# A change to a kernel

A Trainium2 kernel in raw Bass. Each change is traced through the code before it is run; then its result is given, and at the end why.

## The inputs

From the reference program:

~~~python
D_MODEL = 1024
BATCH = 1
SEQ = 512
DEPTH = 2
GDN_HEADS = 8
GDN_HEAD_DIM = 64
GDN_WIDTH = GDN_HEADS * GDN_HEAD_DIM
GDN_CONV = 4
GDN_CHUNK = 64
MLA_HEADS = 8
MLA_Q_RANK = 256
MLA_KV_RANK = 128
MLA_NOPE = 64
MLA_ROPE = 32
MLA_QK = MLA_NOPE + MLA_ROPE
MLA_V = 64
MLA_WIDTH = MLA_HEADS * MLA_V
ROPE_THETA = 10000.0
Q_BLOCK = 128
NEG_INF = -1e30
IN_SPLITS = (GDN_WIDTH, GDN_WIDTH, GDN_WIDTH, GDN_WIDTH, GDN_HEADS, GDN_HEADS, MLA_Q_RANK, MLA_KV_RANK, MLA_ROPE)
IN_COLS = sum(IN_SPLITS)
MIX_WIDTH = GDN_WIDTH + MLA_WIDTH
RWKV_HEADS = 16
RWKV_HEAD_DIM = 64
DECAY_LORA = 64
AAA_LORA = 64
GATE_LORA = 160
RWKV_GN_EPS = 64e-5
D_FF = 4 * D_MODEL
EPS = 1e-6
kernel_name = "hybrid_gdn_mla_rwkv7_adaln"
~~~

The reference program's inputs, by name, type and shape:

~~~text
x: float32 [1, 512, 1024]
c: float32 [1, 1024]
positions: int32 [1, 512]
w_mod: float32 [2, 1024, 6144]
b_mod: float32 [2, 6144]
w_in0: float32 [1, 1024, 2480]
gdn_conv_w: float32 [1, 4, 1536]
gdn_a_log: float32 [1, 8]
gdn_dt_bias: float32 [1, 8]
gdn_norm_gain: float32 [1, 64]
mla_q_norm_gain: float32 [1, 256]
mla_kv_norm_gain: float32 [1, 128]
mla_w_uq: float32 [1, 256, 768]
mla_w_ukv: float32 [1, 128, 1024]
mla_q_head_gain: float32 [1, 96]
mla_k_head_gain: float32 [1, 96]
w_out0: float32 [1, 1024, 1024]
rwkv_mu: float32 [1, 6, 1024]
rwkv_w_r: float32 [1, 1024, 1024]
rwkv_w_k: float32 [1, 1024, 1024]
rwkv_w_v: float32 [1, 1024, 1024]
rwkv_w_o: float32 [1, 1024, 1024]
rwkv_w0: float32 [1, 1024]
rwkv_w1: float32 [1, 1024, 64]
rwkv_w2: float32 [1, 64, 1024]
rwkv_a0: float32 [1, 1024]
rwkv_a1: float32 [1, 1024, 64]
rwkv_a2: float32 [1, 64, 1024]
rwkv_g1: float32 [1, 1024, 160]
rwkv_g2: float32 [1, 160, 1024]
rwkv_k_k: float32 [1, 1024]
rwkv_k_a: float32 [1, 1024]
rwkv_r_k: float32 [1, 16, 64]
rwkv_ln_gain: float32 [1, 1024]
rwkv_ln_bias: float32 [1, 1024]
w_up: float32 [2, 1024, 4096]
w_down: float32 [2, 4096, 1024]
~~~

## The kernel

This version passes the check below. Parts that the changes do not touch are left out, as marked.

~~~python
from contextlib import ExitStack
import concourse.bass as bass
from concourse import mybir
F32 = mybir.dt.float32
I32 = mybir.dt.int32
ALU = mybir.AluOpType
ACT = mybir.ActivationFunctionType
AX = mybir.AxisListType
P = 128
S = 512
D = 1024
KT = D // P
TT = S // P
C = 64
NCH = S // C
FF = 4096
FT = FF // P
GDN_W = 512
GDN_PAIRS = 4
RWKV_PAIRS = 8
HALVES = (slice(0, C), slice(C, P))
GATE_COL = 2048
DQ_COL, DKV_COL, KROPE_COL = 2064, 2320, 2448
REST = 2480 - GATE_COL
QK = 96
NOPE, ROPE, HALF = 64, 32, 16
LEVELS = 6
EPS, L2_EPS, GN_EPS = 1e-6, 1e-12, 64e-5
DECAY = 0.6065306597126334
LN_TABLE = "natural_log"
SUM_SLOTS = {False: [9], True: [3, 5, 6, 8]}
FILLS = [1] * 14
PREPS = {False: [2, 2, 2, 2, 2, 2, 2, 3, 3, 3, 3, 3, 3, 3], True: [1, 1, 0, 0, 1, 2, 1, 1, 1, 1, 2, 2, 2, 2]}
CONST_COLS = {}
_at = 0
for _name, _n in (("ident", P), ("ones", P), ("blk", P), ("istack", C), ("strictT", C), ("inclT", C),
                  ("level", LEVELS * C), ("level1T", C), ("causal", P), ("reset", S), ("invfreq", HALF),
# ... lines 38 to 40 left out
NCONST = _at
# ... lines 42 to 45 left out
def build(nc, I, out):
    with ExitStack() as ctx:
        def sb(name, shape, dt=F32):
            return ctx.enter_context(nc.sbuf_tensor(name, shape, dt))
        def sem(name):
            return ctx.enter_context(nc.semaphore(name))
        PS = ctx.enter_context(nc.psum_tensor("PS", [P, 8, S], F32))
        cst = sb("cst", [P, NCONST])
        def cc(name):
            at, n = CONST_COLS[name]
            return cst[:, at:at + n]
# ... lines 57 to 59 left out
        def level(n):
            return cc("level")[:, (n - 1) * C:n * C]
        def over_chunks(mask, n=NCH):
            return mask.unsqueeze(1).broadcast_to([P, n, C])
        def chunks(x):
            return x.rearrange("p (c t) -> p c t", c=NCH)
        def tokens(x):
            return x.rearrange("p c t -> p (c t)")
        def bank(j):
            return PS[:, j, :].rearrange("p (c t) -> p c t", c=NCH)
        def blocks2(j):
            return PS[:, j:j + 2, :].rearrange("p b (c t) -> p (b c) t", c=4)
        xT = sb("xT", [P, KT, S])
        hT = sb("hT", [P, KT, S])
        bmodT = sb("bmodT", [P, 96])
        t1T = sb("t1T", [P, T1_ROWS])
        t2T = sb("t2T", [P, T2_ROWS])
        modT = sb("modT", [P, 48])
        cond = sb("cond", [P, KT])
        cond_t = sb("cond_t", [P, 2, KT])
        sq = sb("sq", [P, 2, S])
        rs = sb("rs", [P, 2, S])
        ones1 = sb("ones1", [P, 1])
        ARENA = 40400
        arena = sb("arena", [P, ARENA])
        cursor = [0]
        def region(*shape):
            n = 1
            for x in shape:
                n *= x
            a = arena[:, cursor[0]:cursor[0] + n]
            cursor[0] += n
            assert cursor[0] <= ARENA, (cursor[0], shape)
            if len(shape) == 2:
                a = a.rearrange("p (a b) -> p a b", a=shape[0])
            if len(shape) == 3:
                a = a.rearrange("p (a b c) -> p a b c", a=shape[0], b=shape[1])
            return a
# ... lines 98 to 104 left out
        cursor[0] = 0
        mix0 = region(KT, S)
        pw = region(4, KT, P)
        EARLY_AT = cursor[0]
# ... lines 109 to 111 left out
        RB = [region(NCH, C) for _ in range(2)]
# ... lines 113 to 119 left out
        GROW_AT = cursor[0]
        ktok = [region(NCH, C) for _ in range(2)]
        RK = [region(NCH, C) for _ in range(2)]
        BROW_AT = cursor[0]
# ... lines 124 to 127 left out
        PAIR_END = cursor[0]
        Grow, Brow = (arena[:, at:at + GDN_PAIRS * S].rearrange("p (a b) -> p a b", a=GDN_PAIRS)
                      for at in (GROW_AT, BROW_AT))
        Gp = region(S)
        cb = region(3, S + 3)
        gcol, bcol, glast = region(NCH), region(NCH), region(NCH)
        gatew = region(KT, 16)
        mwring2 = region(2, KT, P)
        MACC2_AT = cursor[0]
        macc2 = region(4 * D)
        rA, rE, rB = tokens(AKs)[0:8], tokens(AKV)[0:8], tokens(WTs)[0:8]
        cursor[0] = PAIR_END
        xr, xk = region(KT, S), region(KT, S)
        lora = region(4, S)
        lw = pw[:, 3].rearrange("p k f -> p (k f)")[:, 0:4 * P].rearrange("p (a b) -> p a b", a=4)
        xv = mix0
        xx = arena[:, EARLY_AT:EARLY_AT + KT * S].rearrange("p (k s) -> p k s", k=KT)
        lw1 = arena[:, EARLY_AT + KT * S:EARLY_AT + KT * S + KT * 288].rearrange("p (k f) -> p k f", k=KT)
        cursor[0] = KT * S
        mlaw = region(KT, 416)
        assert cursor[0] <= EARLY_AT
        uq = region(2, 768)
        ukv = region(D)
# ... lines 151 to 162 left out
        prob = region(TT, S)
        probT = region(TT, S)
        negm, den, rden = region(TT), region(TT), region(TT)
        ropet = [x.rearrange("p a b -> p (a b)").rearrange("p (r t h d) -> p r t h d", r=4, t=TT, h=8)
                 for x in (prob, probT)]
        WRING_AT = cursor[0]
        assert cursor[0] <= MACC2_AT
        cursor[0] = 0
        hid = region(FT, S)
        MLP_AT = cursor[0]
        mwring1 = region(2, KT, 256)
        macc1 = region(6 * D)
        assert cursor[0] <= WRING_AT
        cursor[0] = WRING_AT
        wring = region(2, KT, 256)
        assert cursor[0] <= MACC2_AT
        cursor[0] = MLP_AT
        xout = region(2, D)
        tabs_landed, x_landed, cst_landed = sem("tabs_landed"), sem("x_landed"), sem("cst_landed")
        tabs_T, tabs_ready, x_T, x_ready = sem("tabs_T"), sem("tabs_ready"), sem("x_T"), sem("x_ready")
        cond_tanh, cond_ready = sem("cond_tanh"), sem("cond_ready")
        mw_landed = [sem("mw0_landed"), sem("mw1_landed")]
        pmw_landed = [sem("pmw0_landed"), sem("pmw1_landed")]
        lw1_landed = sem("lw1_landed")
        mw_used = sem("mw_used")
        macc_ready, mod_summed, mod_ready = sem("macc_ready"), sem("mod_summed"), sem("mod_ready")
        vec, act_, pool_ = sem("vec_steps"), sem("act_steps"), sem("pool_steps")
        sq_ready, sq_used, rstd_ready, h_ready = (
            sem("sq_ready"), sem("sq_used"), sem("rstd_ready"), sem("h_ready"))
        w_landed = [sem("w0_landed"), sem("w1_landed")]
        w_used, tile_out, tile_taken = sem("w_used"), sem("tile_out"), sem("tile_taken")
        gw_landed, rows_out, rows_t, rows_e, rows_l, rows_done, rows_bc, gates_ready = (
            sem("gw_landed"), sem("rows_out"), sem("rows_t"), sem("rows_e"), sem("rows_l"), sem("rows_done"),
            sem("rows_bc"), sem("gates_ready"))
        pw_landed = [sem(f"pw{j}_landed") for j in range(4)]
        lw_landed, low_out, proj_out, proj_act, proj_vec = (
# ... lines 199 to 229 left out
        class Steps:
            def __init__(self, eng, sem_):
                self.eng, self.sem, self.n, self.off = eng, sem_, 0, 0
            def __call__(self, ins):
                self.n += 1
                ins.then_inc(self.sem, 1)
                self.eng.wait_ge(self.sem, self.off + self.n)
            def tell(self, ins, sem_, value):
                ins.then_inc(sem_, 1)
                self.eng.wait_ge(sem_, value)
            def loop(self, count, steps, body):
                start = self.n
                with self.eng.Fori(0, count) as i:
                    self.off = i * steps
                    body(i)
                assert self.n - start == steps, f"the loop has {self.n - start} steps"
                self.off, self.n = 0, start + count * steps
        small8 = sb("small8", [8, 4])
        posT = sb("posT", [P, TT])
        gate_cols = sb("gate_cols", [P, KT])
        tmp_r = sq
        one = cc("eps")[:, 3:4]
        BLK = {"o0": 0, "up0": 4, "down0": 20, "o1": 36, "up1": 40, "down1": 56}
        TIL = {"o0": 0, "up0": 8, "down0": 40, "o1": 48, "up1": 56, "down1": 88}
        X_DONE = [None, 4 + 8, 4 + 48, 4 + 56]
        SHIFT, SCALE, GATE = (0, 24), (8, 32), (16, 40)
        def rotate(do, eng, a, x):
            tt = eng.tensor_tensor
            flat = x.rearrange("p t h d -> p (t h) d")
            do(tt(flat, flat, ssh[:, a].unsqueeze(2).broadcast_to([P, TT * 8, QK]), ALU.mult))
            do(tt(flat, flat, gains[:, a].unsqueeze(1).broadcast_to([P, TT * 8, QK]), ALU.mult))
            x1, x2 = x[:, :, :, NOPE:NOPE + HALF], x[:, :, :, NOPE + HALF:QK]
            cos, sin = (trig[:, :, b].unsqueeze(2).broadcast_to([P, TT, 8, HALF]) for b in range(2))
            for r, (y, f) in enumerate(((x1, cos), (x2, sin), (x2, cos), (x1, sin))):
                do(tt(ropet[a][:, r], y, f, ALU.mult))
            do(tt(x1, ropet[a][:, 0], ropet[a][:, 1], ALU.subtract))
            do(tt(x2, ropet[a][:, 2], ropet[a][:, 3], ALU.add))
        block = ctx.enter_context(nc.Block())
        @block.sync
        def _(sp):
            sp.dma_start(cst[:], I["const"][:, :]).then_inc(cst_landed, 16)
            def table(dst, src):
                sp.dma_start(dst, src).then_inc(tabs_landed, 16)
# ... lines 273 to 289 left out
            with sp.Fori(0, 4) as i:
                for s in range(2):
                    sp.wait_ge(mw_used, i * 2 + s + 1)
                    sp.dma_start(mwring[:, s], wm[:, :, bass.ds(i * 512 + s * 256, 256)]).then_inc(mw_landed[s], 16)
            win = I["w_in0"][0].rearrange("(k p) n -> p k n", p=P)
            sp.wait_ge(mod_ready, 1)
            sp.wait_ge(x_ready, KT)
            sp.dma_start(gatew, win[:, :, GATE_COL:GATE_COL + 16]).then_inc(gw_landed, 16)
# ... lines 298 to 308 left out
            def stream(name, wv, rows):
                b = BLK[name]
                n = wv.shape[2] // 256 * rows
                per = 2 * rows
                with sp.Fori(0, n // per) as i:
                    for s in range(per):
                        sp.wait_ge(w_used, i * per + b + s + 1)
                        r, col = s % rows, s // rows
                        sp.dma_start(wring[:, s % 2],
                                     wv[:, r * KT:(r + 1) * KT, bass.ds(i * 512 + col * 256, 256)]
                                     ).then_inc(w_landed[s % 2], 16)
            def view(w):
                return w.rearrange("(k p) n -> p k n", p=P)
            sp.wait_ge(macc_ready, 2)
            stream("o0", view(I["w_out0"][0]), 1)
            stream("up0", view(I["w_up"][0]), 1)
            stream("down0", view(I["w_down"][0]), 4)
            sp.wait_ge(tile_taken, 4 + 48)
            for name, a, n in (("rwkv_w1", 0, 64), ("rwkv_a1", 64, 64), ("rwkv_g1", 128, 160)):
                sp.dma_start(lw1[:, :, a:a + n], view(I[name][0])).then_inc(lw1_landed, 16)
            wp = [view(I[n][0]) for n in ("rwkv_w_r", "rwkv_w_k", "rwkv_w_v")]
            with sp.Fori(0, RWKV_PAIRS) as i:
                for j in range(3):
# ... lines 332 to 347 left out
        def _(pe):
            def mm(o, l, r, first=True, last=True):
                return pe.matmul(o, l, r, start=first, stop=last)
            def heads(o, l, r, c, first=True, last=True):
                for h in HALVES:
                    m = mm(o[h, c], l[h, c], r[h, c], first, last)
                return m
            def turned(o, src, by=None):
                for c in range(NCH):
                    for h in HALVES:
                        m = mm(o[h, c], src[h, c], istack[h] if by is None else by[h, c])
                return m
# ... lines 360 to 366 left out
            for k in range(KT):
                if k >= 2:
                    pe.wait_ge(x_ready, k - 1)
                for t in range(TT):
                    m = pe.transpose(PS[:, 4 + k % 2, t * P:(t + 1) * P], xtok[:, t, k * P:(k + 1) * P], ident)
                m.then_inc(x_T, 1)
            def mod_sums(acc, n, phase):
                pe.wait_ge(macc_ready, phase + 1)
                for j in range(n):
                    m = mm(PS[:, 7, j:j + 1], acc[:, j * P:(j + 1) * P], ones1[:])
                m.then_inc(mod_summed, 1)
            def norm_sums(idx):
                for k in range(KT):
                    pe.wait_ge(sq_ready, idx * KT + k + 1)
                    m = mm(PS[:, 6, :], ones, sq[:, k % 2], k == 0, k == KT - 1)
                    m.then_inc(sq_used, 1)
            norm_sums(0)
            mod_sums(macc, 16, 0)
            pe.wait_ge(gw_landed, 16)
            for j in range(2):
# ... lines 387 to 390 left out
            def projection(pair, j, src, landed, taken):
                for k in range(KT):
                    if k == 0:
                        pe.wait_ge(pw_landed[j], landed)
                        if taken is not None:
                            pe.wait_ge(proj_act, taken)
                    m = mm(PS[:, 6 + j % 2, :], pw[:, j, k], src[:, k], k == 0, k == KT - 1)
                    if k == KT - 1:
                        m.then_inc(proj_out, 1)
                    yield
# ... lines 401 to 413 left out
            def decayed(n, rw):
                pe.wait_ge(r1_ready, n)
                pe.wait_ge(fm_ready, 12 + (n - GDN_PAIRS) * 3 if rw else n * 3)
                for j, k in enumerate((S2, S3) if rw else (kf,)):
                    for c in range(NCH):
                        m = heads(blocks2(2 * j), chunks(k), R1.rearrange("p c a t -> p c (a t)"), c)
                m.then_inc(a_out, 1)
            def outputs(n, rw):
                k = n % 2
                pe.wait_ge(us_ready, 7 * n)
                pe.wait_ge(query_ready, n)
                for c in range(NCH):
                    for h in HALVES:
                        o = bank(4)[h, c]
                        mm(o, Hs[h, c], chunks(query_k[k])[h, c], True, False)
                        m = mm(o, U[h, c], RB[k][h, c], False, not rw)
                        if rw:
                            m = mm(o, Vs[k][h, c], RK[k][h, c], False, True)
                m.then_inc(y_out, 1)
            def post_sum(value, j, b):
                pe.wait_ge(post_sq, value)
                mm(PS[:, b, :], blk, sq[:, j]).then_inc(post_ss, 1)
# ... lines 436 to 506 left out
            def second_half(m, base, rw, count, fill):
# ... lines 508 to 531 left out
                if coming:
# ... lines 533 to 535 left out
                    turned(bank(2), chunks(vf)).then_inc(vs_out, 1)
                    turned(bank(3), chunks(S2 if rw else tmp), dgate if rw else None).then_inc(btok_out, 1)
                    fill(1)
                    if rw:
# ... lines 540 to 565 left out
                    def fill(k, source=early):
                        for _ in range(k):
                            next(source, None)
# ... lines 569 to 573 left out
            def gdn_sums(i):
                pe.wait_ge(head_sq, i * 2 + 2)
                for j in range(2):
                    m = mm(PS[:, 4 + j, :], blk, sq[:, j])
                m.then_inc(head_ss, 1)
                yield
            def spread_gates():
                pe.wait_ge(rows_done, 1)
                for p in range(GDN_PAIRS):
                    if p == GDN_PAIRS - 1:
                        pe.wait_ge(gates_ready, 1)
                    for j, src in enumerate((rA, rB)):
                        m = mm(PS[:, 2 * (p % 3) + j, :], cc("headsel")[0:8, p * P:(p + 1) * P], src)
                    if p >= GDN_PAIRS - 2:
                        m.then_inc(rows_bc, 1)
                pe.wait_ge(gates_ready, 2)
            pairs(GDN_PAIRS, 0, False, gdn_sums, [hT] * 4, spread_gates)
            pe.wait_ge(mlaw_landed, 16)
# ... lines 592 to 619 left out
            def turn_qk(hd):
                pe.wait_ge(hslice, hd)
                for t in range(TT):
                    pe.transpose(PS[0:QK, 0, t * P:(t + 1) * P], qh[:, t], ident)
                for t in range(TT):
                    m = pe.transpose(PS[0:QK, 1, t * P:(t + 1) * P], kh[:, t], ident)
                m.then_inc(qkT_out, 1)
            def scores(hd):
                pe.wait_ge(qkT_ready, hd)
                for t in range(TT):
                    mm(PS[:, 2 + t, 0:(t + 1) * P], qhT[0:QK, t * P:(t + 1) * P],
                       khT[0:QK, 0:(t + 1) * P]).then_inc(score_out, 1)
# ... lines 632 to 643 left out
                    if follow:
                        scores(hd + 1)
                    for kt in range(TT):
                        m = mm(PS[a * C:(a + 1) * C, 6 + a, kt * P:S], vh[a][:, kt], probT[:, kt, kt * P:S],
                               kt == 0, kt == TT - 1)
                    m.then_inc(o_out, 1)
            mod_sums(macc2, 32, 1)
            pe.wait_ge(mod_ready, 2)
            turn_qk(1)
            scores(1)
            with pe.Fori(0, 3) as i:
                attend(i, False)
            attend(3, True)
            pe.wait_ge(o_ready, 8)
            def tile(j, src, first, last, base, slot, mt, ready):
                for k in range(KT):
                    if ready is not None:
                        pe.wait_ge(h_ready, ready + k + 1)
                    m = mm(PS[:, j, :], wring[:, slot, k, mt * P:(mt + 1) * P], src[:, base + k],
                           first and k == 0, last and k == KT - 1)
                return m
            def stream(name, src, n, rows, ready=None):
                b, t0 = BLK[name], TIL[name]
                per = 2 * rows
                with pe.Fori(0, n // per) as i:
                    for s in range(per):
                        slot, r = s % 2, s % rows
                        pe.wait_ge(w_landed[slot], (i * (per // 2) + (b + s - slot) // 2 + 1) * 16)
                        for mt in range(2):
                            t = (s // rows) * 2 + mt
                            if r == 0:
                                pe.wait_ge(tile_taken, i * 4 + t0 + t + 1)
                            m = tile(t, src, r == 0, r == rows - 1, r * KT, slot, mt, ready)
                            if mt == 1 and r < rows - 1:
                                m.then_inc(w_used, 1)
                            elif r == rows - 1:
                                m.then_inc(tile_out, 1)
                        if r == rows - 1:
                            mm(PS[0:1, 7, 0:1], ones1[:], ones1[:]).then_inc(w_used, 1)
            stream("o0", mix0, 4, 1)
            norm_sums(1)
            stream("up0", hT, 16, 1, ready=KT)
            pe.wait_ge(tile_taken, 4 + 40)
            stream("down0", hid, 16, 4)
            mod_sums(macc1, 48, 2)
            norm_sums(2)
            pe.wait_ge(lw1_landed, 16 * 3)
            for j, (src, a, m_) in enumerate(((xr, 0, 64), (xk, 64, 64), (xv, 128, P), (xv, 256, 32))):
                for k in range(KT):
                    if j < 3:
                        pe.wait_ge(xmix_ready, j * KT + k + 1)
# ... lines 695 to 717 left out
            stream("up1", hT, 16, 1, ready=3 * KT)
            pe.wait_ge(tile_taken, 4 + 88)
            stream("down1", hid, 16, 4)
            pe.wait_ge(tile_taken, 4 + 96)
            for t in range(TT):
                for hf in range(2):
# ... lines 724 to 730 left out
        def _(dve):
            do = Steps(dve, vec)
            tt, ts, stt = dve.tensor_tensor, dve.tensor_scalar, dve.scalar_tensor_tensor
            dve.memset(ones1[:], 1.0).then_inc(tile_taken, 4)
            dve.wait_ge(tile_taken, 4)
            dve.memset(ones1[:], 1.0).then_inc(w_used, 2)
            dve.wait_ge(w_used, 2)
            dve.memset(ones1[:], 1.0).then_inc(mw_used, 2)
            dve.wait_ge(mw_used, 2)
            dve.memset(ones1[:], 1.0).then_inc(proj_out, 4)
            dve.wait_ge(proj_out, 4)
            dve.memset(ones1[:], 1.0).then_inc(low_out, 3)
            dve.wait_ge(low_out, 3)
            dve.memset(ones1[:], 1.0).then_inc(o_out, 1)
            dve.wait_ge(o_out, 1)
            dve.wait_ge(tabs_landed, 16 * 18)
# ... lines 747 to 756 left out
            do(stt(cond[:], cond_t[:, 1], 1.0, cond_t[:, 0], ALU.add, ALU.mult))
            do.tell(dve.tensor_copy(cond_t[:, 0], cond[:]), cond_ready, 1)
            def mod_block(i):
                for s in range(2):
                    dve.wait_ge(mw_landed[s], i * 16 + 16)
                    do(ts(mblk[:, s], mwring[:, s, 0], cond[:, 0:1], None, ALU.mult))
                    for k in range(1, KT - 1):
                        do(stt(mblk[:, s], mwring[:, s, k], cond[:, k:k + 1], mblk[:, s], ALU.mult, ALU.add))
                    do.tell(stt(macc[:, bass.ds(i * 512 + s * 256, 256)], mwring[:, s, KT - 1], cond[:, KT - 1:KT],
                                mblk[:, s], ALU.mult, ALU.add), mw_used, i * 2 + s + 3)
            do.loop(4, 14, mod_block)
            do.tell(dve.tensor_copy(cond_t[:, 0], cond[:]), macc_ready, 1)
            def mod_finish(layer, phase, a, b):
                dve.wait_ge(mod_summed, phase + 1)
                do(tt(modT[:, a:b], PS[:, 7, 0:b - a], bmodT[:, layer * 48 + a:layer * 48 + b], ALU.add))
                for g in SCALE:
                    if a <= g < b:
                        do(ts(modT[:, g:g + KT], modT[:, g:g + KT], 1.0, None, ALU.add))
                do.tell(dve.tensor_copy(cond_t[:, 0], cond[:]), mod_ready, phase + 1)
            def norm(idx):
                half = idx % 2
                dve.wait_ge(rstd_ready, idx + 1)
                for k in range(KT):
                    do.tell(stt(hT[:, k], xT[:, k], modT[:, SCALE[half] + k:SCALE[half] + k + 1], rs[:, 0],
                                ALU.mult, ALU.mult), hx_ready, idx * KT + k + 1)
            mod_finish(0, 0, 0, 16)
            do.tell(dve.memset(cb[:], 0.0), cb_zeroed, 1)
            norm(0)
            rC = tmp[0:8]
            dve.wait_ge(rows_out, 2)
            do(ts(rA, PS[0:8, 0, :], small8[:, 0:1], None, ALU.add))
            do.tell(stt(rE, rA, -1.0, rA, ALU.mult, ALU.min), rows_e, 1)
            dve.wait_ge(rows_l, 2)
            do(ts(rA, rA, 0.0, None, ALU.max))
            do(tt(rA, rA, rE, ALU.add))
            do(ts(rC, rA, small8[:, 2:3], -1.0, ALU.mult, ALU.mult))
            do(dve.tensor_tensor_scan(rA, reset[0:8, :], rC, 0.0, ALU.mult, ALU.add))
            do.tell(ts(rB, rB, 0.5, 0.5, ALU.mult, ALU.add), rows_done, 1)
            dve.wait_ge(gates_ready, 2)
            do(dve.memset(Hs[:, 0], 0.0))
            def inverse_steps(n, rw):
                q0, t0 = 5 * (n - 1), 6 * (n - 1)
                for lv in range(2, LEVELS + 1):
                    q = q0 + lv - 1
                    dve.wait_ge(p_out, q)
                    do.tell(tt(Pst, bank(1), over_chunks(level(lv)), ALU.mult), ps_ready, q)
                    yield
                    if lv < LEVELS:
                        dve.wait_ge(x_out, 4 * (n - 1) + lv - 1)
                        do.tell(tt(Xs, Xs, bank(2), ALU.add), xs_ready, q + 1)
                    dve.wait_ge(q_out, q)
                    do.tell(tt(XTs, XTs, bank(3), ALU.add), xt_ready, t0 + lv)
                    yield
            def state_steps(n):
                for c in range(NCH - 1):
                    dve.wait_ge(dh_out, 7 * (n - 1) + c + 1)
                    do.tell(stt(Hs[:, c + 1], Hs[:, c], egC[n % 3][:, c:c + 1], PS[:, 0, (c % 2) * C:(c % 2 + 1) * C],
                                ALU.mult, ALU.add), hs_ready, 7 * (n - 1) + c + 1)
                    yield
                    dve.wait_ge(w_out, 7 * (n - 1) + c + 1)
                    do.tell(tt(U[:, c + 1], U[:, c + 1], PS[:, 0, P + (c % 2) * C:P + (c % 2 + 1) * C], ALU.add),
                            us_ready, 7 * (n - 1) + c + 1)
                    yield
# ... lines 820 to 865 left out
            def pairs(count, base, rw, prepare, centre, settle):
                for m in range(-2, count):
                    first_half(m, base, rw, count, prepare, settle)
                    second_half(m, base, rw, count, centre)
                first_half(count, base, rw, count, prepare, settle)
            def silu(x, t):
                return stt(x, t, 1.0, x, ALU.add, ALU.mult)
            def gdn_prepare(i):
# ... lines 874 to 910 left out
                yield
                dve.wait_ge(gates_ready, n + 2)
                do.tell(tt(tmp, kf, S2, ALU.mult), fm_ready, i * 3 + 2)
                yield
# ... lines 915 to 925 left out
            def gdn_settle(i):
                dve.wait_ge(post_rs, i + 1)
                do(tt(mix0[:, i], PS[:, 4, :], rs[:, 0], ALU.mult))
                do.tell(stt(mix0[:, i], mix0[:, i], t2T[:, 59:60], zf[(i + 1) % 3], ALU.mult, ALU.mult), mix_ready, i + 1)
            pairs(GDN_PAIRS, 0, False, gdn_prepare, lambda i: None, gdn_settle)
            TWO_PI = 6.283185307179586
# ... lines 932 to 938 left out
            MAGIC = 12582912.0
# ... lines 940 to 966 left out
                    if (t, a) != (TT - 1, 1):
                        do(ins)
            do.tell(ins, ssh_ready, 1)
            dve.wait_ge(rsh_ready, 1)
            rotate(do, dve, 0, qall)
            do.tell(dve.tensor_copy(cond_t[:, 0], cond[:]), heads_ready, 1)
            mod_finish(0, 1, 16, 48)
            def softmax(at, hd):
                for t in range(TT):
                    dve.wait_ge(score_out, at + t + 1)
                    sc = PS[:, 2 + t, 0:(t + 1) * P]
                    do(tt(PS[:, 2 + t, t * P:(t + 1) * P], PS[:, 2 + t, t * P:(t + 1) * P], causal, ALU.add))
                    do(dve.tensor_reduce(negm[:, t:t + 1], sc, AX.X, ALU.max))
                    do.tell(ts(negm[:, t:t + 1], negm[:, t:t + 1], -float(QK) ** -0.5, None, ALU.mult),
                            max_ready, at + t + 1)
                for t in range(TT):
                    dve.wait_ge(exp_ready, at + t + 1)
                    do(dve.reciprocal(rden[:, t:t + 1], den[:, t:t + 1]))
                    ins = ts(prob[:, t, 0:(t + 1) * P], prob[:, t, 0:(t + 1) * P], rden[:, t:t + 1], None, ALU.mult)
                    if t == TT - 1:
                        do.tell(ins, prob_ready, hd)
                    else:
                        do(ins)
            def attend(i, last=False):
                for a in range(2):
                    hd = i * 2 + a + 1
                    if not (last and a == 1):
                        softmax(i * 8 + a * 4 + 4, hd + 1)
                    dve.wait_ge(o_out, hd + 1)
                    do.tell(dve.tensor_copy(mix0[a * C:(a + 1) * C, i + 4], PS[a * C:(a + 1) * C, 6 + a, :]),
                            o_ready, hd)
            softmax(0, 1)
            do.loop(3, 30, attend)
            attend(3, True)
            def residual(name, n, gate):
                def body(i):
                    for j in range(4):
                        dve.wait_ge(tile_out, i * 4 + TIL[name] + j + 1)
                        x = xT[:, i * 4 + j]
                        do.tell(stt(x, PS[:, j, :], gate_cols[:, bass.ds(i * 4 + j, 1)], x, ALU.mult, ALU.add),
                                tile_taken, i * 4 + TIL[name] + j + 5)
                do(dve.tensor_copy(gate_cols[:], modT[:, gate:gate + KT]))
                do.loop(n // 4, 0, body)
            def relu2(name):
                def body(i):
                    for j in range(4):
                        dve.wait_ge(tile_out, i * 4 + TIL[name] + j + 1)
                        do(ts(tmp_r[:, j % 2], PS[:, j, :], 0.0, None, ALU.max))
                        do.tell(tt(hid[:, i * 4 + j], tmp_r[:, j % 2], PS[:, j, :], ALU.mult),
                                tile_taken, i * 4 + TIL[name] + j + 5)
                do.loop(FT // 4, 4, body)
            residual("o0", KT, GATE[0])
            norm(1)
            relu2("up0")
            residual("down0", KT, GATE[1])
            mod_finish(1, 2, 0, 48)
            norm(2)
            dve.wait_ge(h_ready, 3 * KT)
            do(ts(xx[:, :, 0:1], hT[:, :, 0:1], -1.0, None, ALU.mult))
            for k in range(KT):
                do(tt(xx[:, k, 1:S], hT[:, k, 0:S - 1], hT[:, k, 1:S], ALU.subtract))
            for q, (j, x) in enumerate(((1, xr), (4, xk), (5, xv), (0, xr), (2, xk), (3, xv))):
                if q >= 3:
                    dve.wait_ge(lora_out, (1, 2, 4)[q - 3])
                for k in range(KT):
                    col = t1T[:, j * KT + k:j * KT + k + 1]
                    do.tell(stt(x[:, k], xx[:, k], col, hT[:, k], ALU.mult, ALU.add), xmix_ready, q * KT + k + 1)
            dve.wait_ge(lora_ready, 2)
            for j, r in ((2, P), (3, 32)):
# ... lines 1036 to 1039 left out
            def rwkv_prepare(i):
# ... lines 1041 to 1068 left out
                yield
                dve.wait_ge(gates_ready, GDN_PAIRS + 2 + i + 1)
                do(tt(dgate, over_chunks(istack), egC[n % 3].unsqueeze(2).broadcast_to([P, NCH, C]), ALU.mult))
                yield
# ... lines 1073 to 1081 left out
            def rwkv_centre(i):
                dve.wait_ge(post_ss, 4 + i * 2 + 1)
                do(stt(post, PS[:, 5, :], -1.0 / C, sq[:, 0], ALU.mult, ALU.add))
                do.tell(tt(sq[:, 1], post, post, ALU.mult), post_sq, 4 + i * 2 + 2)
            def rwkv_settle(i):
                n = i + GDN_PAIRS + 1
                dve.wait_ge(post_rs, n)
                do(tt(post, post, rs[:, 1], ALU.mult))
                do(ts(post, post, t1T[:, T1["ln_g"] + i:T1["ln_g"] + i + 1], t1T[:, T1["ln_b"] + i:T1["ln_b"] + i + 1],
                      ALU.mult, ALU.add))
                do(tt(post, post, bonus[n % 3], ALU.add))
                do.tell(tt(hT[:, i], post, zf[n % 3], ALU.mult), mix_ready, n)
# ... lines 1094 to 1099 left out
        def _(act):
# ... lines 1101 to 1107 left out
            def rsqrt(o, ps, scale, eps, sem_, value):
                do(fn(o, ps, ACT.Ln, scale=scale, bias=eps))
                do.tell(fn(o, o, ACT.Exp, scale=-0.5), sem_, value)
            def norm(idx):
                act.preload_act_table_set(LN_TABLE)
                for k in range(KT):
                    if idx:
                        act.wait_ge(tile_taken, X_DONE[idx] - KT + k + 1)
                    if k >= 2:
                        act.wait_ge(sq_used, idx * KT + k - 1)
                    do.tell(fn(sq[:, k % 2], xT[:, k], ACT.Square), sq_ready, idx * KT + k + 1)
                act.wait_ge(sq_used, idx * KT + KT)
                rsqrt(rs[:, 0], PS[:, 6, :], 1.0 / D, eps6, rstd_ready, idx + 1)
                for k in range(KT):
                    act.wait_ge(hx_ready, idx * KT + k + 1)
                    at = SHIFT[idx % 2] + k
                    do.tell(fn(hT[:, k], hT[:, k], ACT.Identity, bias=modT[:, at:at + 1]), h_ready, idx * KT + k + 1)
# ... lines 1125 to 1130 left out
            for p in range(GDN_PAIRS):
                act.wait_ge(rows_bc, 2 if p == GDN_PAIRS - 1 else 1)
                ins = fn(Grow[:, p], PS[:, 2 * (p % 3), :], ACT.Copy)
                do(ins)
# ... lines 1135 to 1139 left out
            def first_half(m, base, rw, count, copies, prepare, settle):
                n = m + base + 1
                if 0 <= m + 2 < count:
                    copies(m + 2, 2)
                if 1 <= m <= count:
                    act.preload_act_table_set(LN_TABLE)
                    settle(m - 1)
                if 0 <= m + 2 < count:
                    prepare(m + 2)
                if 0 <= m + 1 < count and rw:
                    act.wait_ge(akv_out, n + 1 - GDN_PAIRS)
                    do.tell(fn(AKV, bank(2), ACT.Copy), akv_ready, n + 1)
# ... lines 1152 to 1181 left out
            def pairs(count, base, rw, copies, prepare, square, settle):
                copies(0, 0)
                copies(0, 1)
                for m in range(-2, count):
                    first_half(m, base, rw, count, copies, prepare, settle)
                    second_half(m, base, rw, count, copies, square)
                first_half(count, base, rw, count, copies, prepare, settle)
            def gdn_copy(pair_, j):
                act.wait_ge(proj_out, pair_ * 4 + j + 5)
                do.tell(fn(cb[:, j, 3:3 + S], PS[:, 6 + j % 2, :], ACT.Copy), proj_act, pair_ * 5 + j + 1)
# ... lines 1192 to 1215 left out
            def gdn_square(i):
                do.tell(fn(sq[:, 0], PS[:, 4, :], ACT.Square), post_sq, i + 1)
            def gdn_settle(i):
                act.wait_ge(post_ss, i + 1)
                rsqrt(rs[:, 0], PS[:, 5, :], 1.0 / C, eps6, post_rs, i + 1)
# ... lines 1221 to 1249 left out
            def copy_qk(hd):
                act.wait_ge(qkT_out, hd)
                do(fn(qhT[0:QK], PS[0:QK, 0, :], ACT.Copy))
                do.tell(fn(khT[0:QK], PS[0:QK, 1, :], ACT.Copy), qkT_ready, hd)
            def exponentials(at):
                for t in range(TT):
                    act.wait_ge(max_ready, at + t + 1)
                    do.tell(fn(prob[:, t, 0:(t + 1) * P], PS[:, 2 + t, 0:(t + 1) * P], ACT.Exp,
                               bias=negm[:, t:t + 1], scale=float(QK) ** -0.5, accum_out=den[:, t:t + 1]),
                            exp_ready, at + t + 1)
# ... lines 1260 to 1286 left out
            def rwkv_copy(pair_, j):
                act.wait_ge(proj_out, 20 + pair_ * 3 + j + 1)
                if pair_:
                    act.wait_ge(r1_ready, pair_ + GDN_PAIRS)
                if pair_ and j == 2:
                    act.wait_ge(vs_out, pair_ + GDN_PAIRS)
                do.tell(fn((qf, kf, vf)[j], PS[:, 6 + j % 2, :], ACT.Copy), proj_act, 20 + pair_ * 6 + j + 1)
# ... lines 1294 to 1312 left out
            def rwkv_settle(i):
                act.wait_ge(post_ss, 4 + i * 2 + 2)
                rsqrt(rs[:, 1], PS[:, 4, :], 1.0 / C, epsgn, post_rs, i + GDN_PAIRS + 1)
# ... lines 1316 to 1323 left out
        @block.gpsimd
        def _(pool):
            do = Steps(pool, pool_)
            def copy(dst, src):
                pool.wait_ge(cst_landed, 16)
                return pool.tensor_copy(dst, src)
            pool.wait_ge(gates_ready, 2)
            def modulation(wm, i, blocks, first, ring, acc, fills, width):
                step = blocks * width
                def fetch(b):
                    col = bass.ds(i * step + first + b * width, width)
                    pool.dma_start(ring[:, b % 2], wm[:, :, col]).then_inc(pmw_landed[b % 2], 16)
                fetch(0)
                fetch(1)
                for b in range(blocks):
                    pool.wait_ge(pmw_landed[b % 2], i * (8 * blocks) + 16 * (fills + b // 2 + 1))
                    w = ring[:, b % 2]
                    do(pool.tensor_tensor(w, w, cond[:].unsqueeze(2).broadcast_to([P, KT, width]), ALU.mult))
                    do(pool.tensor_tensor(w[:, 0:4], w[:, 0:4], w[:, 4:8], ALU.add))
                    do(pool.tensor_tensor(w[:, 0:2], w[:, 0:2], w[:, 2:4], ALU.add))
                    do(pool.tensor_tensor(acc[:, bass.ds(i * step + b * width, width)], w[:, 0], w[:, 1], ALU.add))
                    if b + 2 < blocks:
                        fetch(b + 2)
            def view(layer):
                return I["w_mod"][layer].rearrange("(k p) n -> p k n", p=P)
            do.loop(GDN_PAIRS, 32, lambda i: modulation(view(0), i, 8, 2048, mwring2, macc2, 0, P))
            do.tell(pool.memset(mwring2[:, 0, 0], 0.0), macc_ready, 2)
            pool.wait_ge(rsh_ready, 1)
            rotate(do, pool, 1, kall)
            pool.wait_ge(heads_ready, 1)
            def slices(hd, slot):
                do(copy(qh, qall[:, :, hd - 1]))
                do(copy(kh, kall[:, :, hd - 1]))
                do.tell(copy(vh[slot], vall[:, :, hd - 1]), hslice, hd)
            def next_slices(i, last=False):
                for a in range(2):
                    hd = i * 2 + a + 1
                    if not (last and a == 1):
                        pool.wait_ge(qkT_out, hd)
                        pool.wait_ge(o_out, hd)
                        slices(hd + 1, 1 - a)
            slices(1, 0)
            do.loop(3, 4, next_slices)
            next_slices(3, True)
            pool.wait_ge(mod_ready, 2)
            pool.wait_ge(tile_taken, 4 + 8)
            do.loop(6, 16, lambda i: modulation(view(1), i, 4, 0, mwring1, macc1, 16, 256))
            do.tell(pool.memset(mwring1[:, 0, 0], 0.0), macc_ready, 3)
def constants():
    import numpy as np
    t = np.zeros((P, NCONST), np.float32)
    def put(name, a):
        at, n = CONST_COLS[name]
        t[:a.shape[0], at:at + n] = a
    j, i = np.meshgrid(np.arange(P) % C, np.arange(C), indexing="ij")
    put("ident", np.eye(P))
    put("ones", np.ones((P, P)))
    put("blk", np.kron(np.eye(2), np.ones((C, C))))
    put("istack", j == i)
    put("strictT", j < i)
    put("inclT", j <= i)
    def doubling(r, c, n):
        return (r >> n == c >> n) & ((r >> (n - 1)) % 2 == 1) & ((c >> (n - 1)) % 2 == 0)
    put("level", np.concatenate([doubling(j, i, n) for n in range(1, LEVELS + 1)], 1))
    put("level1T", doubling(i, j, 1))
    a, b = np.meshgrid(np.arange(P), np.arange(P), indexing="ij")
    put("causal", np.where(b <= a, 0.0, -1e30))
    put("reset", np.tile((np.arange(S) % C != 0).astype(np.float32), (P, 1)))
    put("invfreq", np.tile(np.float32(10000.0) ** (-np.arange(0, ROPE, 2, dtype=np.float32) / ROPE), (P, 1)))
    heads = np.zeros((8, GDN_PAIRS * P))
    for h in range(8):
        heads[h, h * C:(h + 1) * C] = 1
    put("headsel", heads)
    put("eps", np.tile(np.array([EPS, L2_EPS, GN_EPS, 1.0]), (P, 1)))
    return t
def kernel(**inputs):
# ... lines 1400 to 1405 left out
    for name, a in dict(inputs, const=constants()).items():
        a = _np.ascontiguousarray(a)
        arrays[f"in_{name}_dram"] = a
        args[name] = nc.dram_tensor(f"in_{name}_dram", a.shape, _mybir.dt.from_np(a.dtype), kind="ExternalInput").ap()
    out = nc.dram_tensor("out_0_dram", (1, S, D), F32, kind="ExternalOutput").ap()
# ... lines 1411 to 1414 left out
~~~

## The check

Each version is built for the chip and then run in the instruction-level simulator with its race detector on. The run must end, and the outputs must be finite and agree with the reference within bounds. A version can fail by a data race, a semaphore race, a deadlock, NaN or inf, wrong values, a read of memory that it has not written, or a refusal by the build. The simulator fills memory that was never written with NaN and refuses most reads of bytes that still belong to an earlier tile. The race detector takes semaphore waits and drains, with what follows from them, as order. Queue order serves between TensorE's matmuls and transposes, except in the row-tile case below; on another engine it does not order a compute instruction's write after an earlier compute instruction's read, whatever the distance. It also counts as data races, when nothing orders them, two engines on one PSUM bank and 32-partition quadrant, reads included; two matmuls from different row tiles of one tiling mode into one bank and quadrant; and two Pool instructions in which different Q7 cores both read or both write the same 16 partitions, the cores being counted from each operand's start partition. A wait on an engine's compute instruction covers its earlier compute instructions. Most reads of SBUF or PSUM bytes last written under another tensor's name are refused, padding included.

## Change 1, to the kernel above

~~~diff
--- before.py
+++ after.py
@@ -28,6 +28,9 @@
 EPS, L2_EPS, GN_EPS = 1e-6, 1e-12, 64e-5
 DECAY = 0.6065306597126334
 LN_TABLE = "natural_log"
+RING2_PAD = 459
+LAYER0_REST, EARLY_BLOCKS, O0_BLOCKS = 16, 7, 5
+REST_PARTS = ((16, 30), (30, 40), (40, 48))
 SUM_SLOTS = {False: [9], True: [3, 5, 6, 8]}
 FILLS = [1] * 14
 PREPS = {False: [2, 2, 2, 2, 2, 2, 2, 3, 3, 3, 3, 3, 3, 3], True: [1, 1, 0, 0, 1, 2, 1, 1, 1, 1, 2, 2, 2, 2]}
@@ -132,9 +135,11 @@
         cb = region(3, S + 3)
         gcol, bcol, glast = region(NCH), region(NCH), region(NCH)
         gatew = region(KT, 16)
-        mwring2 = region(2, KT, P)
+        cursor[0] += RING2_PAD
+        mwring2 = [region(KT, 256), None]
         MACC2_AT = cursor[0]
         macc2 = region(4 * D)
+        mwring2[1] = region(KT, 256)
         rA, rE, rB = tokens(AKs)[0:8], tokens(AKV)[0:8], tokens(WTs)[0:8]
         cursor[0] = PAIR_END
         xr, xk = region(KT, S), region(KT, S)
@@ -166,7 +171,7 @@
         ropet = [x.rearrange("p a b -> p (a b)").rearrange("p (r t h d) -> p r t h d", r=4, t=TT, h=8)
                  for x in (prob, probT)]
         WRING_AT = cursor[0]
-        assert cursor[0] <= MACC2_AT
+        assert cursor[0] <= MACC2_AT - KT * 256
         cursor[0] = 0
         hid = region(FT, S)
         MLP_AT = cursor[0]
@@ -175,7 +180,7 @@
         assert cursor[0] <= WRING_AT
         cursor[0] = WRING_AT
         wring = region(2, KT, 256)
-        assert cursor[0] <= MACC2_AT
+        assert cursor[0] <= MACC2_AT - KT * 256, (cursor[0], MACC2_AT)
         cursor[0] = MLP_AT
         xout = region(2, D)
         tabs_landed, x_landed, cst_landed = sem("tabs_landed"), sem("x_landed"), sem("cst_landed")
@@ -184,7 +189,8 @@
         mw_landed = [sem("mw0_landed"), sem("mw1_landed")]
         pmw_landed = [sem("pmw0_landed"), sem("pmw1_landed")]
         lw1_landed = sem("lw1_landed")
-        mw_used = sem("mw_used")
+        mw_used, rest_used = sem("mw_used"), sem("rest_used")
+        rest_landed = [sem("rest0_landed"), sem("rest1_landed")]
         macc_ready, mod_summed, mod_ready = sem("macc_ready"), sem("mod_summed"), sem("mod_ready")
         vec, act_, pool_ = sem("vec_steps"), sem("act_steps"), sem("pool_steps")
         sq_ready, sq_used, rstd_ready, h_ready = (
@@ -319,7 +325,6 @@
                                      ).then_inc(w_landed[s % 2], 16)
             def view(w):
                 return w.rearrange("(k p) n -> p k n", p=P)
-            sp.wait_ge(macc_ready, 2)
             stream("o0", view(I["w_out0"][0]), 1)
             stream("up0", view(I["w_up"][0]), 1)
             stream("down0", view(I["w_down"][0]), 4)
@@ -647,7 +652,10 @@
                         m = mm(PS[a * C:(a + 1) * C, 6 + a, kt * P:S], vh[a][:, kt], probT[:, kt, kt * P:S],
                                kt == 0, kt == TT - 1)
                     m.then_inc(o_out, 1)
-            mod_sums(macc2, 32, 1)
+            def rest_sums(part):
+                a, b = REST_PARTS[part]
+                mod_sums(macc2[:, (a - 16) * P:(b - 16) * P], b - a, part + 1)
+            rest_sums(0)
             pe.wait_ge(mod_ready, 2)
             turn_qk(1)
             scores(1)
@@ -681,11 +689,13 @@
                         if r == rows - 1:
                             mm(PS[0:1, 7, 0:1], ones1[:], ones1[:]).then_inc(w_used, 1)
             stream("o0", mix0, 4, 1)
+            rest_sums(1)
             norm_sums(1)
             stream("up0", hT, 16, 1, ready=KT)
             pe.wait_ge(tile_taken, 4 + 40)
+            rest_sums(2)
             stream("down0", hid, 16, 4)
-            mod_sums(macc1, 48, 2)
+            mod_sums(macc1, 48, 4)
             norm_sums(2)
             pe.wait_ge(lw1_landed, 16 * 3)
             for j, (src, a, m_) in enumerate(((xr, 0, 64), (xk, 64, 64), (xv, 128, P), (xv, 256, 32))):
@@ -779,9 +789,20 @@
                 for k in range(KT):
                     do.tell(stt(hT[:, k], xT[:, k], modT[:, SCALE[half] + k:SCALE[half] + k + 1], rs[:, 0],
                                 ALU.mult, ALU.mult), hx_ready, idx * KT + k + 1)
+            def rest_block(b, done=None):
+                dve.wait_ge(rest_landed[b % 2], 16 * (b // 2 + 1))
+                w, o = mwring2[b % 2], macc2[:, b * 256:(b + 1) * 256]
+                do(ts(o, w[:, 0], cond[:, 0:1], None, ALU.mult))
+                for k in range(1, KT - 1):
+                    do(stt(o, w[:, k], cond[:, k:k + 1], o, ALU.mult, ALU.add))
+                do.tell(stt(o, w[:, KT - 1], cond[:, KT - 1:KT], o, ALU.mult, ALU.add), rest_used, b + 1)
+                if done is not None:
+                    do.tell(dve.tensor_copy(cond_t[:, 0], cond[:]), macc_ready, done)
             mod_finish(0, 0, 0, 16)
+            norm(0)
             do.tell(dve.memset(cb[:], 0.0), cb_zeroed, 1)
-            norm(0)
+            for b in range(3):
+                rest_block(b)
             rC = tmp[0:8]
             dve.wait_ge(rows_out, 2)
             do(ts(rA, PS[0:8, 0, :], small8[:, 0:1], None, ALU.add))
@@ -792,6 +813,8 @@
             do(ts(rC, rA, small8[:, 2:3], -1.0, ALU.mult, ALU.mult))
             do(dve.tensor_tensor_scan(rA, reset[0:8, :], rC, 0.0, ALU.mult, ALU.add))
             do.tell(ts(rB, rB, 0.5, 0.5, ALU.mult, ALU.add), rows_done, 1)
+            for b in range(3, EARLY_BLOCKS):
+                rest_block(b, 2 if b == EARLY_BLOCKS - 1 else None)
             dve.wait_ge(gates_ready, 2)
             do(dve.memset(Hs[:, 0], 0.0))
             def inverse_steps(n, rw):
@@ -970,7 +993,7 @@
             dve.wait_ge(rsh_ready, 1)
             rotate(do, dve, 0, qall)
             do.tell(dve.tensor_copy(cond_t[:, 0], cond[:]), heads_ready, 1)
-            mod_finish(0, 1, 16, 48)
+            mod_finish(0, 1, *REST_PARTS[0])
             def softmax(at, hd):
                 for t in range(TT):
                     dve.wait_ge(score_out, at + t + 1)
@@ -1015,11 +1038,25 @@
                         do.tell(tt(hid[:, i * 4 + j], tmp_r[:, j % 2], PS[:, j, :], ALU.mult),
                                 tile_taken, i * 4 + TIL[name] + j + 5)
                 do.loop(FT // 4, 4, body)
-            residual("o0", KT, GATE[0])
+            do(dve.tensor_copy(gate_cols[:], modT[:, GATE[0]:GATE[0] + KT]))
+            for j in range(KT):
+                dve.wait_ge(tile_out, TIL["o0"] + j + 1)
+                do.tell(stt(xT[:, j], PS[:, j % 4, :], gate_cols[:, j:j + 1], xT[:, j], ALU.mult, ALU.add),
+                        tile_taken, TIL["o0"] + j + 5)
+                if j < O0_BLOCKS:
+                    rest_block(EARLY_BLOCKS + j, 3 if j == O0_BLOCKS - 1 else None)
+            mod_finish(0, 2, *REST_PARTS[1])
             norm(1)
-            relu2("up0")
+            for j in range(FT):
+                dve.wait_ge(tile_out, TIL["up0"] + j + 1)
+                do(ts(tmp_r[:, j % 2], PS[:, j % 4, :], 0.0, None, ALU.max))
+                do.tell(tt(hid[:, j], tmp_r[:, j % 2], PS[:, j % 4, :], ALU.mult), tile_taken, TIL["up0"] + j + 5)
+                if j in (2, 5, 8, 11):
+                    b = EARLY_BLOCKS + O0_BLOCKS + (j - 2) // 3
+                    rest_block(b, 4 if b == LAYER0_REST - 1 else None)
+            mod_finish(0, 3, *REST_PARTS[2])
             residual("down0", KT, GATE[1])
-            mod_finish(1, 2, 0, 48)
+            mod_finish(1, 4, 0, 48)
             norm(2)
             dve.wait_ge(h_ready, 3 * KT)
             do(ts(xx[:, :, 0:1], hT[:, :, 0:1], -1.0, None, ALU.mult))
@@ -1327,7 +1364,14 @@
             def copy(dst, src):
                 pool.wait_ge(cst_landed, 16)
                 return pool.tensor_copy(dst, src)
-            pool.wait_ge(gates_ready, 2)
+            def rest_fetch(b):
+                if b >= 2:
+                    pool.wait_ge(rest_used, b - 1)
+                pool.dma_start(mwring2[b % 2], I["w_mod"][0].rearrange("(k p) n -> p k n", p=P)
+                               [:, :, 2048 + b * 256:2048 + (b + 1) * 256]).then_inc(rest_landed[b % 2], 16)
+            pool.wait_ge(mw_used, 8)
+            for b in range(EARLY_BLOCKS + 2):
+                rest_fetch(b)
             def modulation(wm, i, blocks, first, ring, acc, fills, width):
                 step = blocks * width
                 def fetch(b):
@@ -1346,8 +1390,6 @@
                         fetch(b + 2)
             def view(layer):
                 return I["w_mod"][layer].rearrange("(k p) n -> p k n", p=P)
-            do.loop(GDN_PAIRS, 32, lambda i: modulation(view(0), i, 8, 2048, mwring2, macc2, 0, P))
-            do.tell(pool.memset(mwring2[:, 0, 0], 0.0), macc_ready, 2)
             pool.wait_ge(rsh_ready, 1)
             rotate(do, pool, 1, kall)
             pool.wait_ge(heads_ready, 1)
@@ -1365,10 +1407,12 @@
             slices(1, 0)
             do.loop(3, 4, next_slices)
             next_slices(3, True)
+            for b in range(EARLY_BLOCKS + 2, LAYER0_REST):
+                rest_fetch(b)
             pool.wait_ge(mod_ready, 2)
             pool.wait_ge(tile_taken, 4 + 8)
-            do.loop(6, 16, lambda i: modulation(view(1), i, 4, 0, mwring1, macc1, 16, 256))
-            do.tell(pool.memset(mwring1[:, 0, 0], 0.0), macc_ready, 3)
+            do.loop(6, 16, lambda i: modulation(view(1), i, 4, 0, mwring1, macc1, 0, 256))
+            do.tell(pool.memset(mwring1[:, 0, 0], 0.0), macc_ready, 5)
 def constants():
     import numpy as np
     t = np.zeros((P, NCONST), np.float32)
~~~

### Trace

1. Hunks in order.
 - Constants: pad 459; 16 rest blocks split 7/5/4; parts (16,30), (30,40), (40,48).
 - Arena: `mwring2` becomes two [8,256] slots, one before and one after `macc2`. Two asserts are tightened by 2048.
 - Semaphores: `rest_used` and `rest_landed[2]` are new.
 - SP: `wait_ge(macc_ready, 2)` before `stream("o0")` is removed.
 - PE: `rest_sums(0)`, `(1)` and `(2)` go before attention, after o0 and after up0. The `macc1` sums move to phase 4.
 - DVE: `rest_block` is added; the `cb` memset moves after `norm(0)`; blocks 0-6 run early, 7-11 in o0, 12-15 in up0. The o0 and up0 loops are unrolled. Phases run to 4.
 - Pool: the layer 0 modulation loop goes; `rest_fetch` replaces `gates_ready` by `mw_used` 8. `fills` becomes 0 and the last `macc_ready` value 5.

2. Arena. From PAIR_END: Gp 512, cb 3*515 = 1545, 24 for three columns, gatew 128, pad 459, so 2668. Slot 0 is 2668-4716, `macc2` 4716-8812, slot 1 8812-10860. Does `wring` touch slot 0? `assert cursor[0] <= MACC2_AT - KT * 256` stops `wring` at slot 0's start. `xr`, `xk` and `lora` cover PAIR_END to 10240, over the rings and `macc2`, but DVE writes `xr` only after `norm(2)`, past every rest block and sum. PAIR_END is hidden, so the total against 40400 cannot be formed.

3. Removed SP wait. It guarded `wring` against the old Pool ring, and step 2 makes the new ring disjoint. The old wait implied only `gates_ready` 2 plus Pool's loop, not the end of the pairs, so it did not order other readers of the pair area; that order lies in hidden SP lines.

4. Early fetch. `mw_used` starts at 2 and block n of the first modulation brings it to n+3, so 8 means six of eight blocks are done. Blocks 6 and 7 still use `mwring`. Do those bytes meet `mwring2`? The definitions of `mwring`, `mblk`, `macc` and `xtok` are left out; this stays open and carries no weight.

5. Ring protocol. Fetches 0 and 1 are free. Fetch 2 waits `rest_used` 1, fetch 8 waits 7, fetch 15 waits 14. DVE block b waits `rest_landed[b % 2]` at 16*(b//2+1): block 0 at 16, block 7 at 64 on sem 1, block 15 at 128. Each slot semaphore has one DMA in flight, because the refill follows the completion of its block. The early part gives Pool fetches 0-8, needing `rest_used` 7, which DVE reaches before `gates_ready`. Fetches 9 and 10 need 8 and 9, from o0 j=0 and 1; fetch 15 needs block 13, at up0 j=5. No cycle shows.

6. Columns. Part 0 is 14*128 = 1792 = 7*256; part 1 is 1280 = 5*256; part 2 is 1024 = 4*256. `mod_finish(0, 2, 30, 40)` contains 32, so SCALE[1] gets its +1 over 32:40, all within the part. Part 0 holds GATE[0] 16:24, read at o0. Part 2 holds GATE[1] 40:48, read by `residual("down0")` afterwards. Values are right.

7. Unrolled loops. o0: tile_out 1..8, tile_taken 5..12, with banks j % 4. up0: tile_out 9..40, tile_taken 13..44. These equal the old `i * 4 + TIL + j` counts. `rest_block` holds DVE between tiles while PE waits on tile_taken, which is only a delay. The `cb` memset still comes before its own signal, and ACT's `norm(0)` shows no use of `cb`.

8. Layer 1 fills. Each trip of `modulation` has 4 blocks, two per `pmw_landed` semaphore: the wait is i*32 + 16*(0 + b//2 + 1), so 16 first and 5*32+32 = 192 last. With the layer 0 loop gone, `fills` 0 is correct.

9. `macc_ready`. Increments are DVE 1 (early), 2 (block 6), 3 (block 11, o0 j=4), 4 (block 15, up0 j=11), and Pool 5. PE waits `phase + 1`: 1, 2, 3, 4, 5. Can Pool's increment arrive before DVE's fourth? Pool's gates before the layer 1 loop are `rest_used` 14 in `rest_fetch(15)`, `mod_ready` 2 and `tile_taken` 12. `rest_used` 14 is block 13, at up0 j=5. Blocks 14 (j=8) and 15 (j=11) come later on DVE. The 24 layer 1 blocks wait only on `pmw_landed` and Pool's own steps, and `fetch` has no other wait. So Pool's `do.tell(pool.memset(...), macc_ready, 5)` is unordered with DVE's fourth increment.

10. Consequence. DVE's wait for 4 and PE's `pe.wait_ge(macc_ready, 4)` in `rest_sums(2)` can be met by three DVE increments plus Pool's one, with block 15 still open. Does another wait cover it? PE's `tile_taken` 44 just before follows block 15, so PE's data is safe, but Pool's increment is still unordered with these waits. DVE's own wait at 4 has no such cover. The removed code ordered its last increment: Pool's third came after `mod_ready` 2 and `tile_taken` 12, the latter past every wait for 2. Third increment now: Pool is past `tile_taken` 12, which follows j=4, so waits for 3 are ordered. Only 4 is exposed.

11. Bank 7. Part 0 is followed by `pe.wait_ge(mod_ready, 2)`. Part 1 is followed by `norm_sums(1)` in bank 6, and the first dummy matmul of up0 follows `h_ready`, which follows `mod_finish(0, 2)`. Part 2 is followed at once by `stream("down0")`. Its tiles for i=0 wait tile_taken 41..44, already reached. At s=3 `mm(PS[0:1, 7, 0:1], ...)` writes bank 7, quadrant 0, while DVE's `mod_finish(0, 3)` may still read `PS[:, 7, 0:8]`. No wait on `mod_ready` 4 lies between. The Trainium skill's PSUM page names a TensorE write against a VectorE read in one bank and quadrant as a collision. That is a second fault, a data race.

12. Ranking. The exposed wait for 4 sits on DVE at up0 j=11, ahead of the bank 7 dummy, which comes only after four rows of down0. Pool's 24 blocks of two-input work last roughly as long as the rest of up0, so which report fires first is close. Both faults are structural rather than a matter of timing. The forecast is a semaphore race on `macc_ready`, with the bank 7 race as the runner-up.

Verdict before the run: it fails with a semaphore race (chance of passing: 4 in 100).

### Result

The version failed with a data race.

~~~text
PsumBankConflict: PSUM bank conflict (core 0): PE WRITE(PS) and the earlier DVE READ(PS) both use PSUM bank 7, partitions 0-31, and nothing orders them: the earlier instruction is DVE instruction #823 and engine PE is only synchronized with DVE instructions through #822.
Prior Instruction I-10001 : DVE TensorTensor wait:S[mod_summed]>=4 out=[dt.float32@modT_set+40:[[48, 128], [1, 8]]] in=[dt.float32@PS_set+3584:[[4096, 128], [1, 8]], dt.float32@bmodT_set+40:[[96, 128], [1, 8]]] op=AluOpType.add  update:S[vec_steps]++1
Current Instruction I-3033 :  PE Matmult out=[dt.float32@PS_set+3584:[[4096, 1], [1, 1]]] in=[dt.float32@ones1_set:[[1, 128], [1, 1]], dt.float32@ones1_set:[[1, 128], [1, 1]]] start_tensor_calc=True stop_tensor_calc=True tile_size=(128, 32) tile_position=(0, 0)  update:S[w_used]++1
~~~

## Trying a fix

Step 11 found it: PE I-3033 is the `w_used` dummy of `stream("down0")`, and DVE #823 is `mod_finish(0, 3)` reading bank 7. PE needs `mod_ready` 4. Steps 9 and 10 found the second slip: Pool's `macc_ready` increment must follow DVE's fourth.

~~~diff
--- before.py
+++ after.py
@@ -695,4 +695,5 @@
             pe.wait_ge(tile_taken, 4 + 40)
             rest_sums(2)
+            pe.wait_ge(mod_ready, 4)
             stream("down0", hid, 16, 4)
             mod_sums(macc1, 48, 4)
@@ -1413,4 +1414,5 @@
             pool.wait_ge(tile_taken, 4 + 8)
             do.loop(6, 16, lambda i: modulation(view(1), i, 4, 0, mwring1, macc1, 0, 256))
+            pool.wait_ge(macc_ready, 4)
             do.tell(pool.memset(mwring1[:, 0, 0], 0.0), macc_ready, 5)
 def constants():
~~~

`mod_ready` 4 follows DVE's last read of bank 7 and needs only `mod_summed` 4, which PE has already issued, so no cycle arises. Pool's wait puts its increment after the four that the waits for 4 count. DVE's fourth needs fetch 15, issued earlier by Pool, so that wait also ends. No count or space total changes. The remaining risk is a fault after down0 that the first message hid, or an arena overlap in left-out lines. Chance of passing: 88 in 100.

The patched version passed the check.

It was not run on a chip. The pass confirms the order for bank 7. The added `pool.wait_ge(macc_ready, 4)` closes a race that no run reported or tested alone. The first wait also holds down0's opening tiles in banks 0 to 3 until `mod_finish(0, 3)` is done, an overlap given up. "DVE's last read of bank 7" is too wide: `mod_finish(1, 4)` reads it later.

## Why change 1 failed

The rule comes from the check: two engines on one PSUM bank and quadrant need an order, reads included. Before the change, the sums of `macc2` were followed by `pe.wait_ge(mod_ready, 2)`, and no `mod_sums` stood directly before a stream with dummies.

For DVE's own wait for 4 on `macc_ready`, an increment that the wait does not count must be ordered after the wait or after the increments that it counted.

On a chip, 64 matmuls of 512 columns precede the dummy, so overlap needs a long DVE delay. The missing order is real; harm on a chip is unclear (not run).

The trace in hindsight. Step 12 ranked the pair of step 11 second. It said "Pool's 24 blocks of two-input work last roughly as long as the rest of up0" with no count. The semaphore race needs Pool's increment, which follows 24 blocks of four Pool instructions each, the first over 8*256 = 2048 elements per partition. By the Trainium skill's GPSIMD page a two-input add of 2048 fp32 takes about 4.5 us, so that first instruction alone comes to over 100 us across the blocks. The bank conflict needs only the first dummy of down0. Comparing the two triggering instructions would have favoured the bank conflict, though up0's duration was not computed.

The second fault, `macc_ready`, follows from the code, but no run reported it.

Step 10 was wrong that PE's wait for 4 can be met with block 15 still open. PE first waits for `tile_taken` 44, which follows block 15 and DVE's fourth increment, as step 10 itself then notes. Only DVE's own wait for 4 can be met early by Pool's increment, and block 15 is finished there too: `rest_block` has already waited for `rest_used` 16, so only the `tensor_copy` that signals `macc_ready` can be open. Pool's increment is still a semaphore race with DVE's own wait, because it is ordered neither after that wait nor after DVE's fourth increment.

To carry over. When a PSUM result is moved in front of a matmul stream, list every matmul of that stream, dummy ones included, and find what orders each write to the same bank and quadrant after the other engine's read. With two faults found, rank them by when the second access or increment of each is issued.
